# A change to a kernel

A Trainium2 kernel in raw Bass. Each change is traced through the code before it is run; then its result is given, and at the end why.

## The inputs

From the reference program:

~~~python
D_MODEL = 1024
BATCH = 1
SEQ = 512
DEPTH = 1
DEC_BATCH = 8
DEC_SEQ = 1
PAST_LEN = 2048
PAGE_SIZE = 128
N_META = 16
GLA_HEADS = 4
GLA_DK = 64
GLA_DV = 128
GLA_LOWRANK = 16
GLA_GATE_TAU = 16.0
GLA_CHUNK = 64
SWA_HEADS = 8
SWA_KV_HEADS = 2
SWA_HEAD_DIM = 64
SWA_GROUP = SWA_HEADS // SWA_KV_HEADS
WINDOW = 128
SWA_BLOCK = 128
NUM_BUCKETS = 32
MAX_DISTANCE = 128
N_EXPERTS = 32
TOP_K = 4
D_FF = 1024
SWIGLU_ALPHA = 1.702
SWIGLU_LIMIT = 7.0
MOE_BLOCK = 128
RMS_EPS = 1e-6
GLA_QK = GLA_HEADS * GLA_DK
GLA_V = GLA_HEADS * GLA_DV
SWA_Q = SWA_HEADS * SWA_HEAD_DIM
SWA_KV = SWA_KV_HEADS * SWA_HEAD_DIM
MIX_WIDTH = GLA_V + SWA_Q
IN_SIZES = (GLA_QK, GLA_QK, GLA_V, GLA_V, GLA_LOWRANK, SWA_Q, SWA_KV, SWA_KV)
D_IN = GLA_QK * 2 + GLA_V * 2 + GLA_LOWRANK + SWA_Q + SWA_KV * 2
kernel_name = "hymba_gla_swa_sink_moe_step"
_drawn_inputs = setup_inputs
def setup_inputs(seed: int = 0) -> dict:
    key = jax.random.key(seed)
    ks = iter(jax.random.split(key, 32))
    f32 = jnp.float32
    def nrm(shape, scale=1.0):
        return jax.random.normal(next(ks), shape, f32) * scale
    def gain(shape):
        return 1.0 + nrm(shape, 0.1)
    return {
        "x_prompt": nrm((BATCH, SEQ, D_MODEL)),
        "x_sample": nrm((DEC_BATCH, DEC_SEQ, D_MODEL)),
        "state_gla": nrm((DEPTH, DEC_BATCH, GLA_HEADS, GLA_DK, GLA_DV)),
        "cache_swa_k": nrm((DEPTH, DEC_BATCH, WINDOW, SWA_KV_HEADS, SWA_HEAD_DIM)),
        "cache_swa_v": nrm((DEPTH, DEC_BATCH, WINDOW, SWA_KV_HEADS, SWA_HEAD_DIM)),
        "meta_tokens": nrm((N_META, D_MODEL)),
        "rel_bias_table": nrm((NUM_BUCKETS, SWA_HEADS), 0.5),
        "g_mix": gain((DEPTH, D_MODEL)),
        "w_in": nrm((DEPTH, D_MODEL, D_IN), D_MODEL ** -0.5),
        "w_a_up": nrm((DEPTH, GLA_LOWRANK, GLA_QK), GLA_LOWRANK ** -0.5),
        "b_a": nrm((DEPTH, GLA_QK), 0.1),
        "g_gla_out": gain((DEPTH, GLA_DV)),
        "g_swa_out": gain((DEPTH, SWA_Q)),
        "attn_sinks": nrm((DEPTH, SWA_HEADS), 0.5),
        "w_out": nrm((DEPTH, MIX_WIDTH, D_MODEL), MIX_WIDTH ** -0.5),
        "g_ffn": gain((DEPTH, D_MODEL)),
        "w_router": nrm((DEPTH, D_MODEL, N_EXPERTS), D_MODEL ** -0.5),
        "b_router": nrm((DEPTH, N_EXPERTS), 0.01),
        "w_up": nrm((DEPTH, N_EXPERTS, D_MODEL, 2 * D_FF), D_MODEL ** -0.5),
        "b_up": nrm((DEPTH, N_EXPERTS, 2 * D_FF), 0.01),
        "w_down": nrm((DEPTH, N_EXPERTS, D_FF, D_MODEL), D_FF ** -0.5),
        "b_down": nrm((DEPTH, N_EXPERTS, D_MODEL), 0.01),
        "g_final": gain((D_MODEL,)),
    }
def setup_inputs(seed=0):
    import zlib
    import numpy as np
    out = dict(_drawn_inputs(seed))
    spreads = {}
    factors = {'attn_sinks': 8.0, 'b_up': 8.0, 'b_down': 8.0}
    for name, (base, spread) in spreads.items():
        noise = np.random.default_rng([zlib.crc32(name.encode()), seed]).standard_normal(out[name].shape)
        drawn = base * np.exp(spread * noise) if base else spread * noise
        out[name] = jnp.asarray(drawn.astype(out[name].dtype))
    for name, factor in factors.items():
        out[name] = (out[name] * factor).astype(out[name].dtype)
    return out
~~~

## The kernel

This version passes the check below. Parts that the changes do not touch are left out, as marked.

~~~python
import math
from contextlib import ExitStack
import concourse.bass as bass
from concourse import mybir
F32 = mybir.dt.float32
F32R = mybir.dt.float32r
BF16 = mybir.dt.bfloat16
I32 = mybir.dt.int32
U32 = mybir.dt.uint32
ALU = mybir.AluOpType
ACT = mybir.ActivationFunctionType
AX = mybir.AxisListType.X
P = 128
D = 1024
KT = D // P
SEQ, META, NS = 512, 16, 8
SMALL = META + NS
PT = SEQ // P
NTILE = PT + 1
T = SMALL + SEQ
HALF = T // 2
TOK = SEQ + NS
GH, DK, DV, LOWRANK, CHUNK = 4, 64, 128, 16, 64
QH, KVH, HD, WIN = 8, 2, 64, 128
NE, TOPK, FF = 32, 4, 1024
# ... lines 26 to 35 left out
SUB = 64
MAXBLK = NE + TOK * TOPK // SUB + 1
EARLY_TILES = PT
BLKS = MAXBLK + 3
EXTRA = (TOK - 1) // SUB
FAR = 65536.0
ROUND = 12582912.0
UNIT = 2048
# ... lines 44 to 49 stand in the diff
SLOT = [9, 11, 10, 5, 6, 0, 1, 2, 3, 4, 7, 8]
def moe_layer(nc, x_prompt, x_sample, state_gla, cache_k, cache_v, meta, bias_tab, g_mix, w_in, w_a_up, b_a,
              g_gla, g_swa, sinks, w_out, g_ffn, w_router, b_router, w_up, b_up, w_down, b_down, g_final,
# ... lines 53 to 60 left out
    with ExitStack() as ctx:
        def sem(name):
            return ctx.enter_context(nc.semaphore(name))
        base = (nc.sbuf_base + 31) // 32 * 32
# ... lines 65 to 78 left out
        END = room - 64
        keep = Region(KEEP0, END)
        ident = keep("ident", [P, P])
        slots_row = keep("slots_row", [P, P])
        bias_cols = keep("bias_cols", [P, NE, 3 * COLS])
        pos_table = keep("pos_table", [P, NTILE, NE])
        gates = keep("gates", [P, NTILE, TOPK])
# ... lines 86 to 92 stand in the diff
        slot_value = keep("slot_value", [P, NTILE, TOPK])
# ... lines 94 to 99 stand in the diff
        R = Region(RAW0, SPL0)
        raw = R("raw", [P, UPB, UNIT])
        R = Region(SPL0, SPL0 + KT * T * 4)
        x_rows = R("x_rows", [P, HF])
        xT = R("xT", [P, UPU, SUB])
        aT = R("aT", [P, DNU, 2, SUB])
        aT_last = R("aT_last", [P, DNU, 2, SUB])
        act_g = R("act_g", [P, HF])
        act_s = R("act_s", [P, HF])
        act_l = R("act_l", [P, HF])
        y_rows = R("y_rows", [P, HF])
# ... lines 111 to 116 stand in the diff
        t_diag = R("t_diag", [P, NTILE, 2, P])
        t_eps = R("t_eps", [P, 1])
# ... lines 119 to 122 left out
        t_shift = R("t_shift", [P, NTILE])
        t_rank = R("t_rank", [P, NTILE, TOPK])
# ... lines 125 to 130 stand in the diff
        S = Region(spare_at, R.at)
        lst = S("lst", [P, 3, BLKS])
# ... lines 133 to 137 left out
        LAST_DOWN = SLOT[0:DNU]
# ... lines 139 to 144 left out
        R = Region(RAW0, SPL0)
# ... lines 146 to 152 left out
        R = Region(SPL0, KEEP0)
# ... lines 154 to 164 left out
        B = Region(gla0 + 3 * 2 * T * 4, R.at)
# ... lines 166 to 174 left out
        B = Region(R.at, R.at + NS * 2 * DV * 4)
# ... lines 176 to 192 left out
        before = R("before", [P, P], BF16)
# ... lines 194 to 206 left out
        B = Region(SPL0, SPL0 + KT * T * 4)
        a_gla = B("a_gla", [P, GH, P])
        B.at += UPU * SUB * 4
        blk_diag = B("blk_diag", [BLKS, 3, BLKS])
        lg_parts = B("lg_parts", [P, P])
# ... lines 212 to 217 stand in the diff
        B = Region(RAW0, w_ab_end)
        w_out_sb = B("w_out_sb", [P, KT, D])
        xr = B("xr", [P, D])
        B = Region(w_c0, x_at)
# ... lines 222 to 231 left out
        B = Region(x_at + D * 4, SPL0)
# ... lines 233 to 245 left out
        B = Region(tables_at, SPL0 + KT * T * 4)
# ... lines 247 to 251 left out
        key = B("key", [P, NE])
# ... lines 253 to 265 left out
        ps = ctx.enter_context(nc.psum_tensor("ps", [P, 8, 512], F32))
        ld_x = [sem(f"ld_x{t}") for t in range(NTILE)]
        ld_win = [sem(f"ld_win_{c}") for c in "abcd"]
        ld_tables, ld_gmix, ld_small, ld_biases = sem("ld_tables"), sem("ld_gmix"), sem("ld_small"), sem("ld_biases")
# ... lines 270 to 293 left out
        h2T_psum, h2T_ready, part_psum, part_copied, lg_psum, top_ready, gate_exp, routed = (
            sem("h2T_psum"), sem("h2T_ready"), sem("part_psum"), sem("part_copied"), sem("lg_psum"), sem("top_ready"), sem("gate_exp"), sem("routed"))
        pos_psum, over_made, over_psum, table_made = sem("pos_psum"), sem("over_made"), sem("over_psum"), sem("table_made")
        order_made, order_psum = sem("order_made"), sem("order_psum")
        mixer_left = sem("mixer_left")
# ... lines 299 to 304 stand in the diff
        hit_ready, list_psum, idx_ready, gathered = sem("hit_ready"), sem("list_psum"), sem("idx_ready"), sem("gathered")
        dests_made, lists_psum, lists_ready = sem("dests_made"), sem("lists_psum"), sem("lists_ready")
        y_free, x_held = sem("y_free"), sem("x_held")
        xT_ready, x0_psum = sem("xT_ready"), sem("x0_psum")
# ... lines 309 to 316 left out
        ld_gfinal, t_summed, t_root, t_y, t_stored = sem("ld_gfinal"), sem("t_summed"), sem("t_root"), sem("t_y"), sem("t_stored")
        dve_own, act_own, pool_own = sem("dve_own"), sem("act_own"), sem("pool_own")
# ... lines 319 to 332 left out
        class Own:
            def __init__(self, eng, s, start=0):
                self.eng, self.s, self.start, self.n = eng, s, start, 0
            def step(self, ins):
                ins.then_inc(self.s, 1)
                self.n += 1
                return ins
            def settle(self):
                self.eng.wait_ge(self.s, self.start + self.n)
            def do(self, ins):
                self.step(ins)
                self.settle()
# ... lines 345 to 351 left out
        def block_count(e):
            return e.value_load(NB_ROW, min_val=NE + 1, max_val=MAXBLK)
        def scattered_blocks(e):
# ... lines 355 to 360 stand in the diff
            at = slice(b, b + 1) if isinstance(b, int) else bass.ds(b, 1)
            return e.value_load(blk_row[0:1, at], min_val=0, max_val=NE - 1)
        def is_new(e, b):
            at = slice(BLKS + b, BLKS + b + 1) if isinstance(b, int) else bass.ds(b + BLKS, 1)
            return e.value_load(blk_row[0:1, at], min_val=0, max_val=1)
        def column(b):
            return slice(b, b + 1) if isinstance(b, int) else bass.ds(b, 1)
        FIRST_BANKS, TURN_BANKS = (3, 2), ((0, 1), (7, 5), (7, 5))
        POS_BANK, ORDER_BANK, TABLE_AT = 4, 6, 2 * NE
# ... lines 370 to 373 left out
        def _(pool):
            own = Own(pool, pool_own)
# ... lines 376 to 403 left out
            for t in range(NTILE):
                first = SEQ - META if t == 0 else P * (t - 1)
# ... lines 406 to 425 left out
            pool.drain().then_inc(mixer_left, 1)
# ... lines 427 to 429 left out
            pool.sem_inc(y_free, 1)
            pool.wait_ge(h2_stored, 16 * EARLY_TILES)
            pool.wait_ge(slots_cleared, CLEARED)
# ... lines 433 to 438 stand in the diff
                    pool.wait_ge(x0_psum, 2 * b)
                elif not (isinstance(b, int) and b == 0):
                    pool.wait_ge(x_held, b - 1)
                if o is not None:
# ... lines 443 to 449 stand in the diff
                pool.wait_ge(y_ready, b + 2)
                pool.sem_inc(rows_asked, 1)
                pool.indirect_dma_start(slot_halves, bass.IndirectOffsetOnAxis(ap=out_idx[:, 0:1], axis=0),
                                        y_rows[:], None, bounds_check=last_out,
                                        oob_is_err=False).then_inc(scattered, 16)
            gather(0)
# ... lines 456 to 465 stand in the diff
            last = scattered_blocks(pool)
            with pool.Fori(2, last) as b:
# ... lines 468 to 471 left out
                pool.sem_inc(y_free, 1)
                scatter(b - 1, o)
                assert o.n == COPIES
            last = scattered_blocks(pool)
# ... lines 476 to 478 left out
            pool.sem_inc(y_free, 1)
        @block.sync
        def _(sp):
            def load_up(e, j, cond):
                src = w_up[0, column(e)].rearrange("a (p c) n -> c p (a n)", c=UPU)[j]
                if cond is None:
                    sp.dma_start(raw[:, SLOT[j], :], src).then_inc(landed[j], 16)
# ... lines 486 to 491 stand in the diff
                    sp.dma_start(raw[:, SLOT[UPU + j], :], src).then_inc(landed[UPU + j], 16)
# ... lines 493 to 499 stand in the diff
            for i in range(PT):
                sp.dma_start(x_sb[:, 1 + i, :], x_prompt[0, P * i:P * i + P, :]).then_inc(ld_x[1 + i], 16)
            for c, (dst, c0, c1) in enumerate(((w_a_cols, GA, SV), (w_b_cols, 0, GV), (w_c_cols, GV, GA), (w_d_cols, SV, DIN))):
                sp.dma_start(dst[:], w_in[0, :, c0:c1].rearrange("(k p) n -> p k n", p=P)).then_inc(ld_win[c], 16)
            for q in range(4):
                quad = slice(NE * q, NE * q + NE)
                half = slice(HF * (q // 2), HF * (q // 2) + HF)
                sp.dma_start(b_stage[quad, 0:2, :], b_up[0].rearrange("e (a n) -> e a n", a=2)[:, :, half]).then_inc(ld_biases, 16)
                sp.dma_start(b_stage[quad, 2, :], b_down[0][:, half]).then_inc(ld_biases, 16)
            sp.dma_start(states[:], state_gla[0].rearrange("b (r h) k v -> (h k) b r v", h=2)).then_inc(ld_sample, 16)
            sp.wait_ge(hT_psum, 2 * NTILE)
            for src, dst in ((cache_k, k_s), (cache_v, v_s)):
                for j0, j1 in ((0, WIN - 16), (WIN - 16, WIN - 1)):
                    sp.dma_start(dst[j0:j1, :, :], src[0, :, j0 + 1:j1 + 1].rearrange("b j g d -> j b (g d)")).then_inc(ld_sample, 16)
# ... lines 514 to 541 left out
            sp.dma_start(g_ffn_bc[:], g_ffn[0:1, :].to_broadcast([P, D])).then_inc(ld_attn, 16)
# ... lines 543 to 550 left out
            for t in range(NTILE):
                n, lo = (NS, META) if t == 0 else (P, 0)
                first = SEQ if t == 0 else P * (t - 1)
                if t == PT:
# ... lines 555 to 559 left out
                    load_up(0, 2, None)
                    sp.wait_ge(pv_psum, PT)
# ... lines 562 to 567 stand in the diff
                sp.wait_ge(h2_ready, t + 1)
                if t == PT:
                    sp.wait_ge(slots_cleared, CLEARED)
# ... lines 571 to 593 stand in the diff
                                 slot_dram[TOPK * SEQ:TOPK * (SEQ + NS), HF * i:HF * i + HF]).then_inc(t_loaded[0], 16)
            def load_last_down(e, j):
                src = w_down[0, column(e)].rearrange("a (p c r) n -> c p (a r n)", c=DNU, r=2)[j]
                sp.wait_ge(up_used, UPU * sent + (UPU + j + 1))
                sp.dma_start(raw[:, LAST_DOWN[j], :], src).then_inc(last_down_landed[j], 16)
            def unit_is_free(j):
                if j < UPU:
                    sp.wait_ge(up_used, UPU * sent + (UPU + j + 1))
                else:
                    sp.wait_ge(dn_used, DNU * nb + (j - UPU + 1))
# ... lines 604 to 610 left out
            e_dn = expert(sp, nb - 1)
# ... lines 612 to 625 left out
        def _(act):
            own = Own(act, act_own)
            with nc.allow_non_contiguous_dma(reason="columns of small tables"):
# ... lines 629 to 631 left out
                act.dma_start(vec_rows[KT:KT + GH, :], g_gla[0:1, :].to_broadcast([GH, P])).then_inc(ld_gmix, 16)
# ... lines 633 to 645 left out
            act.sem_inc(skew_filled, 1)
            act.wait_ge(w_a_cleared, 2)
            with nc.allow_non_contiguous_dma(reason="columns of small tables"):
# ... lines 649 to 652 left out
                act.dma_start(sink_bc[:], sinks[0:1, :].to_broadcast([P, QH])).then_inc(ld_small, 16)
# ... lines 654 to 656 left out
            def copy_colp(n):
                name = COLP[n // 2][0]
                half = slice(HALF * (n % 2), HALF * (n % 2) + HALF)
                src = ps[:, n % 4, 0:HALF]
# ... lines 661 to 675 left out
                act.activation(dst, src, func, **kw).then_inc(colp_copied, 1)
# ... lines 677 to 704 left out
            act.sem_inc(gv_copied, 1)
            act.sem_inc(sig_made, 1)
            act.sem_inc(sv_copied, 1)
# ... lines 708 to 739 left out
            def move_pT(t):
                for q in range(4):
                    g, part = q // 2, q % 2
# ... lines 743 to 865 left out
        def _(dve):
# ... lines 867 to 1002 left out
            def take_gla(t):
                r = rows[t]
                bank = 2 if t else 0
# ... lines 1006 to 1009 left out
                for i in range(2):
                    dve.tensor_copy(dst[0:r, 0:D // 2].rearrange("p (h v) -> p h v", h=GH)[:, i:GH:2, :],
                                    ps[0:r, bank + i, 256:512].rearrange("p (h v) -> p h v", h=2)).then_inc(o_copied, 1)
            def scores(t):
# ... lines 1014 to 1029 left out
                dve.sem_inc(max_ready, 1)
            def take_attention(t):
# ... lines 1032 to 1041 left out
                dve.sem_inc(pv_copied, 1)
            def gla_variance(t):
                r = rows[t]
                scratch = a_gla[0:r].rearrange("p h q -> p (h q)") if t else var_small[:]
                src = mix if t else mix_small
# ... lines 1047 to 1049 left out
            def variances(t):
                r = rows[t]
                scratch = a_gla[0:r].rearrange("p h q -> p (h q)") if t else var_small[:]
                src = mix if t else mix_small
# ... lines 1054 to 1058 left out
                dve.sem_inc(m_var, 1)
            def make_mix(t):
# ... lines 1061 to 1070 left out
                dve.sem_inc(mix_ready, 1)
            def take_mixT(t, halves):
                r = rows[t]
                for hf in halves:
                    dve.wait_ge(mixT_psum, 2 * t + hf + 1)
                    if t:
                        dve.wait_ge(part_psum, t)
# ... lines 1078 to 1080 left out
            def residual(t):
# ... lines 1082 to 1094 left out
                dve.sem_inc(x2_var, 1)
# ... lines 1096 to 1101 left out
            def choose(t):
                r = rows[t]
                dve.wait_ge(lg_psum, t + 1)
# ... lines 1105 to 1109 left out
                dve.sem_inc(top_ready, 1)
            def route(t):
# ... lines 1112 to 1122 left out
                dve.sem_inc(routed, 1)
# ... lines 1124 to 1135 left out
            def compare(at, tiles=NTILE):
                everywhere = [P, tiles, 2, SUB]
                dve.tensor_tensor(hit[:, 0:tiles], slots_row[:, 1:SUB + 1].unsqueeze(1).unsqueeze(1).to_broadcast(everywhere),
                                  at.unsqueeze(3).to_broadcast(everywhere),
# ... lines 1140 to 1149 stand in the diff
                                              m_keep[:, 0:EARLY_TILES, 0:1], ALU.add, ALU.mult))
                step(dve.tensor_scalar(early_pad[:], ps[:, 0, EARLY_TILES:EARLY_TILES + 1], float(SUB), -1.0, ALU.min, ALU.mult))
                settle()
# ... lines 1153 to 1181 left out
            for t in range(NTILE):
# ... lines 1183 to 1197 left out
                if t + 2 < NTILE:
                    mask_gla(t + 2)
# ... lines 1200 to 1208 stand in the diff
                do(dve.scalar_tensor_tensor(own_pos[:], bc(start, 1, [P, NTILE, NE]), float(SUB), pos_table[:], ALU.mult, ALU.add))
                do(dve.tensor_tensor(own_pos_k[:], chosen[:], bc(own_pos[:], 2, [P, NTILE, TOPK, NE]), ALU.mult))
                do(dve.tensor_reduce(dest[:], own_pos_k[:], AX, ALU.add))
                do(dve.tensor_scalar(dest_block[:], dest[:], 1.0 / SUB, -0.5 - 0.5 / SUB, ALU.mult, ALU.add))
                do(dve.tensor_scalar(dest_block[:], dest_block[:], ROUND, -ROUND, ALU.add, ALU.add))
                do(dve.scalar_tensor_tensor(dest_slot[:], dest_block[:], -float(SUB), dest[:], ALU.mult, ALU.add))
            def placements(k):
# ... lines 1216 to 1220 left out
                dve.sem_inc(dests_made, 1)
            def lists():
                dve.wait_ge(lists_psum, 1)
                told = ps[:, 5, P:P + BLKS]
                real, token, row = lst[:, 0], lst[:, 1], lst[:, 2]
                step(dve.tensor_scalar(real, told, 0.0, -(FAR + 1.0), ALU.is_gt, ALU.mult))
                do(dve.tensor_scalar(token, told, 0.5 / TOPK, -0.5, ALU.mult, ALU.add))
                step(dve.scalar_tensor_tensor(out_idx_all[:], told, far_half[:], real, ALU.add, ALU.add))
                do(dve.tensor_scalar(token, token, ROUND, -ROUND, ALU.add, ALU.add))
                do(dve.tensor_scalar(row, token, 2.0, far_half[:], ALU.mult, ALU.add))
                do(dve.scalar_tensor_tensor(row_idx_all[:], row, 1.0, real, ALU.add, ALU.add))
                dve.sem_inc(lists_ready, 1)
# ... lines 1233 to 1256 left out
            do(dve.scalar_tensor_tensor(key[:], slots_row[:, 0:NE], 2.0, key_many[:], ALU.mult, ALU.subtract))
            step(dve.tensor_scalar(key_many[:], key_many[:], weight[:, 0:1], 0.5, ALU.mult, ALU.add))
            do(dve.tensor_scalar(key[:], key[:], weight[:, 1:2], None, ALU.mult))
# ... lines 1260 to 1266 stand in the diff
            do(dve.tensor_reduce(own_cols[:], own_pair[:], AX, ALU.add))
            do(dve.tensor_scalar(blocks_ahead[:], key[0:NE, :], own_cols[:, 0:1], own_cols[:, 1:2], ALU.is_gt, ALU.mult))
            dve.sem_inc(order_made, 1)
# ... lines 1270 to 1284 left out
            settle()
            dve.sem_inc(over_made, 1)
            dve.wait_ge(over_psum, 1)
# ... lines 1288 to 1299 stand in the diff
                dve.wait_ge(up_used, UPU * b + UPU)
                dve.tensor_scalar(act_g[:], ps[:, banks[0], :], LIMIT, None, ALU.min).then_inc(g_ready, 1)
                dve.tensor_scalar(act_l[:], ps[:, banks[1], :], LIMIT, -LIMIT, ALU.min, ALU.max).then_inc(up_read, 1)
# ... lines 1303 to 1307 left out
            def turn(dst_at, src_at, done):
                for side in range(2):
                    for group in range(2):
                        rows_in = slice(SUB * side + 32 * group, SUB * side + 32 * group + 32)
                        for parity in range(2):
# ... lines 1313 to 1322 stand in the diff
                dve.wait_ge(a_ready, b + 1)
                turn(lambda p, group: dst[p, :, :, 32 * group:32 * group + 32],
                     lambda p, parity: act_g[p].rearrange("p (q r c t) -> p q c t r", q=2, c=DNU, t=2)[:, parity], aT_ready)
# ... lines 1326 to 1333 left out
            def gate_hits(o, b, side):
# ... lines 1335 to 1342 left out
                dve.tensor_tensor(t_hit[:, :, side], t_hit[:, :, side], bc(t_gate[:], 2, [P, NTILE, SUB]),
# ... lines 1344 to 1351 stand in the diff
            dve.wait_ge(down_staged, 2)
            pick_columns(own, expert(dve, 2), 0)
# ... lines 1354 to 1380 stand in the diff
            dve.sem_inc(xT_ready, 16)
            step, do, settle = own.step, own.do, own.settle
            gate_hits(own, last - 1, 0)
# ... lines 1384 to 1390 left out
            dve.wait_ge(aT_ready, 8 * last)
# ... lines 1392 to 1394 left out
            def last_norm(t):
# ... lines 1396 to 1398 left out
                dve.wait_ge(ld_gfinal, 16)
                dve.scalar_tensor_tensor(t_x2[t][0:r, :], t_x2[t][0:r, :], t_stat[0:r, t, 2:3], g_final_bc[0:r, :], ALU.mult,
                                         ALU.mult).then_inc(t_y, 1)
            def weigh_slots(t):
# ... lines 1403 to 1412 left out
                if t in SEEDED:
                    dve.sem_inc(t_summed, 1)
            def add_products(t):
# ... lines 1416 to 1418 left out
                dve.sem_inc(t_summed, 1)
# ... lines 1420 to 1432 left out
        def _(pe):
# ... lines 1434 to 1455 left out
            def column_product(n):
# ... lines 1457 to 1464 left out
                if name == "ga":
                    for k in range(KT):
                        part = slice(32 * (k % 4), 32 * (k % 4) + 32)
# ... lines 1468 to 1505 left out
            def state_products(p):
# ... lines 1507 to 1510 left out
                for c in ((0,) if p == 0 else (2 * p - 1, 2 * p)):
                    t, r0, n = (0, 0, META) if c == 0 else (p, CHUNK * ((c - 1) % 2), CHUNK)
                    for h in range(GH):
                        part, pair = head(h)
# ... lines 1515 to 1535 left out
            for b in range(NS):
                for h in range(GH):
                    part, pair = head(h)
# ... lines 1539 to 1602 left out
            def gla_weights(t):
                pe.wait_ge(max_ready, t)
                a, z = cols[t]
                for h in range(GH):
                    part, pair = head(h)
                    ins = mm(ps[:, 2 + h % 2, P * pair:P * pair + P], kd[part, pair, a:z], qd[part, pair, a:z], start=True, stop=True)
                ins.then_inc(a_psum, 1)
            def unread(n):
                for i in range(n):
                    mm(ps[:, 7, :], ident[:], t_x2[1][:, 0:4 * P], start=True, stop=True)
            def gla(t):
# ... lines 1614 to 1619 left out
                for pair in range(2):
                    for h in (2 * pair, 2 * pair + 1):
                        mm(ps[:, 2 + h % 2, o_at(h)], a_gla[:, h, :], gv[:, t, DV * h:DV * h + DV], start=True, stop=False,
                           skip_group_check=True)
                    for odd, c in ((0, 0), (1, 1), (0, 1), (1, 0)):
                        part = slice(DK * odd, DK * odd + DK)
# ... lines 1626 to 1656 left out
            def mix_out(t):
                r = rows[t]
                src = mix if t else mix_small
# ... lines 1660 to 1707 left out
            def router(t):
# ... lines 1709 to 1713 left out
                ins.then_inc(part_psum, 1)
            def sum_parts(t):
                r = rows[t]
                pe.wait_ge(part_copied, t + 1)
                mm(ps[0:r, 7, 256:256 + NE], lg_parts[:, 0:r], sum_ident[:], start=True, stop=True).then_inc(lg_psum, 1)
# ... lines 1719 to 1727 left out
            def find(b, tiles=NTILE):
                pe.wait_ge(hit_ready, b + 1)
                for t in range(tiles):
                    ins = mm(ps[:, 5, 0:4], hit[:, t].rearrange("p u s -> p (u s)"), slot_cols[:, t, :], start=(t == 0),
                             stop=(t == tiles - 1))
                ins.then_inc(list_psum, 1)
# ... lines 1734 to 1737 left out
            def turn_rows(b):
                pe.wait_ge(gathered, 16 * b + 16)
                for a in range(2):
# ... lines 1741 to 1752 stand in the diff
                    pe.wait_ge(up_seeded, 1)
                if j in (0, 4):
                    pe.wait_ge(xT_ready, 8 + 2 * j)
                pe.wait_ge(landed[j], 32)
                up_products(j, xT_first, FIRST_BANKS)
# ... lines 1758 to 1788 left out
                    ins = mm(dst, before[:], m_keep[:, t, :], start=(t == 0), stop=True)
# ... lines 1790 to 1802 stand in the diff
                   stop=True).then_inc(over_psum, 1)
            def up(b):
                pe.wait_ge(up_seeded, b + 1)
                pe.wait_ge(xT_ready, 16 * b + 16)
                for j in range(UPU):
                    pe.wait_ge(landed[j], 16 * b + 16)
# ... lines 1809 to 1839 stand in the diff
                                     raw[:, units[j], D * r + HF * i:D * r + HF * i + HF], start=False,
                                     stop=(j == DNU - 1 and r == 1), skip_group_check=True)
                    ins.then_inc(dn_used, 1)
# ... lines 1843 to 1848 left out
                ins.then_inc(hitT_psum, 1)
# ... lines 1850 to 1859 stand in the diff
            nb = block_count(pe)
            with pe.Fori(3, nb) as b:
                up(b)
                down(b - 1, aT, SLOT[UPU:])
# ... lines 1864 to 1870 stand in the diff
                for n in range(2):
                    for k in ON_TENSOR[t]:
# ... lines 1873 to 1882 left out
            def small_slots():
                pe.wait_ge(t_loaded[0], 32)
                for n in range(2):
                    half = slice(SUB * n, SUB * n + NS * TOPK)
                    mm(ps[0:SMALL, pair_bank(0) + n, :], small_hitT[half, :], t_small[half, :], start=False, stop=False,
                       skip_group_check=True)
# ... lines 1889 to 1929 left out
~~~

## The check

Each version is built for the chip and then run in the instruction-level simulator with its race detector on. The run must end, and the outputs must be finite and agree with the reference within bounds. A version can fail by a data race, a semaphore race, a deadlock, NaN or inf, wrong values, a read of memory that it has not written, or a refusal by the build. The simulator fills memory that was never written with NaN and refuses most reads of bytes that still belong to an earlier tile.

## Change 1, to the kernel above

~~~diff
--- before.py
+++ after.py
@@ -44,6 +44,8 @@
 COLS = D // 2 // 32
 UPU, DNU = 8, 4
 UPB = UPU + DNU
+AHEAD = 3
+BY_LANDING = list(range(AHEAD, UPU)) + list(range(AHEAD))
 HF = D // 2
 SQRT_HD = HD ** -0.5
 NVEC = 2 * KT + 2
@@ -86,7 +88,7 @@
         up_cols = keep("up_cols", [P, 2 * COLS])
         down_cols = keep("down_cols", [P, COLS])
         blk_start = keep("blk_start", [P, BLKS])
-        blk_row = keep("blk_row", [1, 2 * BLKS + 3], I32)
+        blk_row = keep("blk_row", [1, 2 * BLKS + 4], I32)
         hit = keep("hit", [P, NTILE, 2, SUB], BF16)
         shifted = keep("shifted", [P, NTILE])
         slot_cols = keep("slot_cols", [P, NTILE, 4], BF16)
@@ -94,6 +96,7 @@
         found = keep("found", [P, 1])
         far_half = keep("far_half", [P, 1])
         row_idx = keep("row_idx", [P, 1], I32)
+        row_idx_fourth = keep("row_idx_fourth", [P, 1], I32)
         out_idx = keep("out_idx", [P, 1], I32)
         out_idx_all = keep("out_idx_all", [P, BLKS], I32)
         row_idx_all = keep("row_idx_all", [P, BLKS], I32)
@@ -111,6 +114,7 @@
         R = Region(SPL0 + KT * T * 4, WORK0 - 4 * D)
         x_hold = R("x_hold", [P, HF])
         xT_first = R("xT_first", [P, UPU, SUB])
+        ahead_at = R.at
         y_pair = R("y_pair", [P, 2, HF])
         g_final_bc = R("g_final_bc", [P, D])
         t_sq = R("t_sq", [P, D])
@@ -125,6 +129,7 @@
         t_gate = R("t_gate", [P, NTILE])
         t_hit = R("t_hit", [P, NTILE, 2, SUB])
         t_hitT = R("t_hitT", [P, NTILE, P])
+        assert ahead_at + AHEAD * UNIT * 4 <= R.at
         own_pos = R("own_pos", [P, NTILE, NE])
         spare_at = R.at
         own_pos_k = R("own_pos_k", [P, NTILE, TOPK, NE])
@@ -212,6 +217,7 @@
         tables_at = B.at
         B = Region(gla0, gla0 + 3 * 2 * T * 4)
         gla_state = B("gla_state", [P, 9, 2, DV])
+        ahead = nc.alloc_sbuf_tensor_at("ahead", [P, AHEAD, UNIT], F32, offset=base + ahead_at)
         chosen = nc.alloc_sbuf_tensor_at("chosen", [P, NTILE, TOPK, NE], F32, offset=base + chosen_at)
         assert chosen_at + NTILE * TOPK * NE * 4 <= R.at
         k_diag = Region(RAW0, RAW0 + UNIT * 4)("k_diag", [SMALL, NS, 2 * P])
@@ -299,6 +305,7 @@
         slots_cleared, CLEARED = ld_tables, 4 * 16
         hits_made, hitT_psum, hitT_copied = cols_made, vec_psum, vec_ready
         banks_written = skew_psum
+        ahead_landed, AHEAD_LANDED = ld_biases, 8 * 16
         landed = [sem(f"landed{j}") for j in range(UPB)]
         rows_asked = weights_asked = sem("asked")
         up_used, dn_used = sem("up_used"), sem("dn_used")
@@ -355,6 +362,8 @@
             return e.value_load(blk_row[0:1, 2 * BLKS + 1:2 * BLKS + 2], min_val=NE, max_val=MAXBLK - 1)
         def sent_blocks(e):
             return e.value_load(blk_row[0:1, 2 * BLKS + 2:2 * BLKS + 3], min_val=NE - 1, max_val=MAXBLK - 2)
+        def second_is_other(e):
+            return e.value_load(blk_row[0:1, 2 * BLKS + 3:2 * BLKS + 4], min_val=0, max_val=1)
         def expert(e, b):
             if isinstance(b, int) and b == 0:
                 return 0
@@ -433,6 +442,7 @@
             last_row = pool.to_reg(2 * TOK - 1)
             last_out = pool.to_reg(2 * TOK * TOPK - 1)
             def gather(b, o=None):
+                idx = row_idx_fourth if isinstance(b, int) and b == 3 else row_idx
                 if o is None:
                     pool.wait_ge(idx_ready, b + 1)
                 if isinstance(b, int) and b in (1, 2, 3):
@@ -443,7 +453,7 @@
                     o.do(pool.tensor_copy(row_idx[:], row_idx_all[:, column(b)]))
                 pool.sem_inc(rows_asked, 1)
                 pool.indirect_dma_start(x_rows[:], None, xn_halves,
-                                        bass.IndirectOffsetOnAxis(ap=row_idx[:, 0:1], axis=0),
+                                        bass.IndirectOffsetOnAxis(ap=idx[:, 0:1], axis=0),
                                         bounds_check=last_row, oob_is_err=False).then_inc(gathered, 16)
             def scatter(b, o):
                 o.do(pool.tensor_copy(out_idx[:], out_idx_all[:, column(b)]))
@@ -456,10 +466,10 @@
             pool.wait_ge(h2_stored, 16 * NTILE)
             gather(1)
             gather(2)
+            gather(3)
             pool.wait_ge(mixer_left, 4)
             pool.wait_ge(lists_ready, 1)
             nb = block_count(pool)
-            gather(3, own)
             pool.wait_ge(slots_cleared, CLEARED)
             scatter(0, own)
             before_loop = own.n
@@ -486,6 +496,9 @@
                 else:
                     sp.sem_inc(weights_asked, 1)
                     sp.dma_start(raw[:, SLOT[j], :], src, cond=cond).then_inc(landed[j], 16)
+            def load_ahead(e, j, cond):
+                src = w_up[0, column(e)].rearrange("a (p c) n -> c p (a n)", c=UPU)[j]
+                sp.dma_start(ahead[:, j, :], src, cond=cond).then_inc(ahead_landed, 16)
             def load_down(e, j, cond):
                 src = w_down[0, column(e)].rearrange("a (p c r) n -> c p (a r n)", c=DNU, r=2)[j]
                 if cond is None:
@@ -493,7 +506,7 @@
                 else:
                     sp.sem_inc(weights_asked, 1)
                     sp.dma_start(raw[:, SLOT[UPU + j], :], src, cond=cond).then_inc(landed[UPU + j], 16)
-            for j in range(UPU):
+            for j in range(UPB):
                 sp.sem_inc(landed[j], 16)
             sp.dma_start(x_sb[0:META, 0, :], meta).then_inc(ld_x[0], 16)
             sp.dma_start(x_sb[META:SMALL, 0, :], x_sample.rearrange("b s d -> (b s) d")).then_inc(ld_x[0], 16)
@@ -562,6 +575,8 @@
                     load_up(0, 3, None)
                     sp.wait_ge(mixT_psum, 2 * NTILE)
                     load_up(0, 4, None)
+                    for j in range(AHEAD):
+                        load_ahead(1, j, None)
                     sp.wait_ge(out_psum, NTILE)
                     for j in range(5, UPU):
                         load_up(0, j, None)
@@ -571,23 +586,45 @@
                 sp.dma_start(xn_dram[first:first + n, :], h2[lo:lo + n, :]).then_inc(h2_stored, 16)
                 if t < PT:
                     sp.dma_start(xr[:], x_prompt[0, P * t:P * t + P, :]).then_inc(ld_xr, 16)
+            for j in range(2):
+                load_down(0, j, None)
+            sp.wait_ge(part_psum, NTILE)
             sp.wait_ge(h2_stored, 16 * NTILE)
             sp.wait_ge(caches_stored, 2 * 16)
-            sp.wait_ge(lg_psum, NTILE)
-            for j in range(DNU):
+            for j in range(2, DNU):
                 load_down(0, j, None)
+            def load_downs(b):
+                e_dn, new_dn = expert(sp, b - 1), is_new(sp, b - 1)
+                for j in range(DNU):
+                    sp.wait_ge(dn_used, DNU * b + (j + 1))
+                    load_down(e_dn, j, new_dn)
             sp.wait_ge(table_made, 1)
+            e_up, new_up = expert(sp, 2), is_new(sp, 2)
+            other = second_is_other(sp)
+            sp.wait_ge(ahead_landed, AHEAD_LANDED + 16 * AHEAD)
+            for n, j in enumerate(range(AHEAD, UPU)):
+                sp.wait_ge(up_used, UPU + n + 1)
+                load_up(e_up, j, new_up)
+                if n < AHEAD:
+                    sp.sem_inc(landed[n], 16)
+                    load_ahead(e_up, n, other)
+            e_up, new_up = expert(sp, 3), is_new(sp, 3)
+            for n, j in enumerate(range(AHEAD)):
+                sp.wait_ge(up_used, 2 * UPU - AHEAD + n + 1)
+                load_up(e_up, j, None)
+            for n, j in enumerate(range(AHEAD, UPU)):
+                sp.wait_ge(up_used, 2 * UPU + n + 1)
+                load_up(e_up, j, new_up)
+            load_downs(3)
+            sp.wait_ge(up_used, 3 * UPU)
+            sp.dma_start(g_final_bc[:], g_final.rearrange("(a n) -> a n", a=1).to_broadcast([P, D])).then_inc(ld_gfinal, 16)
             nb = block_count(sp)
-            sp.dma_start(g_final_bc[:], g_final.rearrange("(a n) -> a n", a=1).to_broadcast([P, D])).then_inc(ld_gfinal, 16)
-            with sp.Fori(2, nb) as b:
+            with sp.Fori(4, nb) as b:
                 e_up, new_up = expert(sp, b), is_new(sp, b)
-                e_dn, new_dn = expert(sp, b - 1), is_new(sp, b - 1)
                 for j in range(UPU):
                     sp.wait_ge(up_used, UPU * b + (j + 1 - UPU))
                     load_up(e_up, j, new_up)
-                for j in range(DNU):
-                    sp.wait_ge(dn_used, DNU * b + (j + 1))
-                    load_down(e_dn, j, new_dn)
+                load_downs(b)
             def load_small():
                 for i in range(2):
                     sp.dma_start(t_small[SUB * i:SUB * i + NS * TOPK, :],
@@ -1140,10 +1177,11 @@
                                   ALU.is_equal).then_inc(hit_ready, 1)
             def indices(b):
                 dve.wait_ge(list_psum, b + 1)
-                if b:
+                if b in (1, 2):
                     dve.wait_ge(gathered, 16 * b)
                 do(dve.tensor_reduce(found[:], ps[:, 5, 0:4], AX, ALU.add))
-                dve.tensor_scalar(row_idx[:], found[:], far_half[:], None, ALU.add).then_inc(idx_ready, 1)
+                dve.tensor_scalar((row_idx_fourth if b == 3 else row_idx)[:], found[:], far_half[:], None,
+                                  ALU.add).then_inc(idx_ready, 1)
             def early_list():
                 dve.wait_ge(pos_psum, 1)
                 step(dve.scalar_tensor_tensor(early_pos[:].unsqueeze(2), ps[:, 0, 0:EARLY_TILES].unsqueeze(2), 1.0,
@@ -1200,9 +1238,10 @@
                 if t == PT - 1:
                     early_list()
                     stage_first()
-            def find_third():
-                e = expert(dve, 2)
-                do(dve.tensor_scalar(shifted[:].unsqueeze(2), pos_table[:, :, column(e)], blk_start[:, 2:3], None, ALU.subtract))
+            def find_rows(b):
+                e = expert(dve, b)
+                do(dve.tensor_scalar(shifted[:].unsqueeze(2), pos_table[:, :, column(e)], blk_start[:, column(b)], None, ALU.subtract))
+                dve.wait_ge(list_psum, b)
                 compare(shifted[:].unsqueeze(2))
             def destinations():
                 start = ps[:, ORDER_BANK, 0:NE]
@@ -1260,7 +1299,9 @@
             do(dve.tensor_tensor(key_many[:], key_many[:], key[:], ALU.subtract))
             do(dve.tensor_tensor(key_many[:], key_many[:], many, ALU.mult))
             do(dve.tensor_tensor(key[:], key[:], key_many[:], ALU.add))
-            do(dve.memset(key[:, 0:1], -1.0))
+            step(dve.memset(key[:, 0:1], -1.0))
+            step(dve.memset(key[:, 1:2], -0.5))
+            settle()
             step(dve.tensor_tensor(own_pair[:, 0, :], key[0:NE, :], ident[0:NE, 0:NE], ALU.mult))
             step(dve.tensor_tensor(own_pair[:, 1, :], blk_count[0:NE, :], ident[0:NE, 0:NE], ALU.mult))
             settle()
@@ -1288,12 +1329,14 @@
             step(dve.tensor_copy(blk_start[:], ps[:, ORDER_BANK, TABLE_AT + 2 * BLKS:TABLE_AT + 3 * BLKS]))
             step(dve.tensor_copy(blk_row[0:1, 0:2 * BLKS], ps[0:1, ORDER_BANK, TABLE_AT:TABLE_AT + 2 * BLKS]))
             step(dve.tensor_copy(blk_row[0:1, 2 * BLKS:2 * BLKS + 1], blk_cols[0:1, 3:4]))
+            step(dve.tensor_scalar(blk_row[0:1, 2 * BLKS + 3:2 * BLKS + 4], ps[0:1, ORDER_BANK, TABLE_AT + 2:TABLE_AT + 3], 1.0, None,
+                                   ALU.not_equal))
             for i in (1, 2):
                 step(dve.tensor_scalar(blk_row[0:1, 2 * BLKS + i:2 * BLKS + i + 1], blk_cols[0:1, 3:4], -float(i), None, ALU.add))
             settle()
             dve.sem_inc(table_made, 1)
             dve.sem_inc(mixer_left, 1)
-            find_third()
+            find_rows(2)
             dve.wait_ge(mixer_left, 4)
             dve.wait_ge(slots_cleared, CLEARED)
             def clamp(b, banks=(0, 1)):
@@ -1313,10 +1356,14 @@
                             rows_out = slice(SUB * side + 32 * parity, SUB * side + 32 * parity + 32)
                             dve.transpose(dst_at(rows_out, group), src_at(rows_in, parity)).then_inc(done, 1)
             def turn_x(b, part):
-                early = 6
-                first, last = ((0, early), (early, UPU))[part]
+                if isinstance(b, int) and b == 3:
+                    first, last = ((AHEAD, UPU), (0, AHEAD))[part]
+                    used = (UPU - AHEAD, UPU)[part]
+                else:
+                    first, last = ((0, 6), (6, UPU))[part]
+                    used = last
                 dve.wait_ge(x_held, b)
-                dve.wait_ge(up_used, UPU * b + (last - UPU))
+                dve.wait_ge(up_used, UPU * b + (used - UPU))
                 turn(lambda p, group: xT[p, first:last, 32 * group:32 * group + 32],
                      lambda p, parity: x_hold[p].rearrange("p (q r c) -> p q c r", q=2, c=UPU)[:, parity, first:last], xT_ready)
             def turn_a(b, dst):
@@ -1344,8 +1391,11 @@
                                   ALU.mult).then_inc(hits_made, 1)
             clamp(0, FIRST_BANKS)
             indices(2)
+            find_rows(3)
             swiglu(own, 0)
             turn_a(0, aT)
+            indices(3)
+            destinations()
             dve.wait_ge(aT_ready, 8)
             clamp(1)
             dve.wait_ge(up_staged, 2)
@@ -1354,27 +1404,30 @@
             dve.wait_ge(up_seeded, 2)
             stage_up().then_inc(up_staged, 1)
             swiglu(own, 1)
-            destinations()
             for k in range(TOPK):
                 placements(k)
-            lists()
-            before_loop = own.n
-            last = scattered_blocks(dve)
-            with dve.Fori(2, last) as b:
-                STEPS = 3
-                o = Own(dve, dve_own, b * STEPS + (before_loop - 2 * STEPS))
+            def third_round(o, b, ahead_of_stage):
                 dve.wait_ge(dn_used, DNU * b + DNU)
                 turn_a(b - 1, aT)
+                if ahead_of_stage:
+                    lists()
                 stage(o, b)
                 turn_x(b + 1, 0)
                 dve.wait_ge(aT_ready, 8 * b)
                 clamp(b)
                 turn_x(b + 1, 1)
                 swiglu(o, b)
+            third_round(own, 2, True)
+            before_loop = own.n
+            last = scattered_blocks(dve)
+            with dve.Fori(3, last) as b:
+                STEPS = 3
+                o = Own(dve, dve_own, b * STEPS + (before_loop - 3 * STEPS))
+                third_round(o, b, False)
                 assert o.n == STEPS, o.n
             last = scattered_blocks(dve)
             nb = block_count(dve)
-            own = Own(dve, dve_own, last * STEPS + (before_loop - 2 * STEPS))
+            own = Own(dve, dve_own, last * STEPS + (before_loop - 3 * STEPS))
             dve.wait_ge(dn_used, DNU * last + DNU)
             turn_a(last - 1, aT)
             stage(own, last)
@@ -1741,12 +1794,13 @@
                     for c in range(4):
                         ins = pe.transpose(ps[0:SUB, TURN_BANKS[b][a], P * c:P * c + P], x_rows[:, 4 * a + c:HF:UPU], ident[:])
                     ins.then_inc(x0_psum, 1)
-            def up_products(j, rows_in, banks):
+            def up_products(j, rows_in, banks, unit=None, at_end=UPU - 1):
+                weights = raw[:, SLOT[j], :] if unit is None else unit
                 for bank in range(2):
                     for i in range(2):
                         c = FF * bank + HF * i
-                        ins = mm(ps[SUB * i:SUB * i + SUB, banks[bank], :], rows_in[:, j, :],
-                                 raw[:, SLOT[j], c:c + HF], start=False, stop=(j == UPU - 1), skip_group_check=True)
+                        ins = mm(ps[SUB * i:SUB * i + SUB, banks[bank], :], rows_in[:, j, :], weights[:, c:c + HF], start=False,
+                                 stop=(j == at_end), skip_group_check=True)
                 ins.then_inc(up_used, 1)
             def first_up(j):
                 if j == 0:
@@ -1790,13 +1844,12 @@
             ins.then_inc(pos_psum, 1)
             first_up(5)
             find(1)
-            for j in range(6, UPU):
-                first_up(j)
             mark_written((0, 1))
+            first_up(6)
+            unread(2)
             pe.wait_ge(order_made, 1)
             mm(ps[:, ORDER_BANK, 0:NE], ones_f[0:NE, :], blocks_ahead[:], start=True, stop=True).then_inc(order_psum, 1)
-            turn_rows(1)
-            pe.drain().then_inc(mixer_left, 1)
+            first_up(7)
             def table():
                 pe.wait_ge(over_made, 1)
                 mm(ps[:, ORDER_BANK, TABLE_AT:TABLE_AT + 3 * BLKS], ones_f[:], blk_diag[:].rearrange("p a b -> p (a b)"), start=True,
@@ -1809,31 +1862,37 @@
                     up_products(j, xT, (0, 1))
             def second_up():
                 pe.wait_ge(up_seeded, 2)
-                for j in range(UPU):
-                    if j in (0, 2):
-                        pe.wait_ge(xT_ready, 24 + 4 * j)
-                    if j == 2:
-                        find(2)
-                    up_products(j, xT, (0, 1))
-                    if j == 6:
+                pe.wait_ge(xT_ready, 32)
+                for n, j in enumerate(BY_LANDING):
+                    if n in (1, 3):
+                        find(2 + n // 2)
+                    up_products(j, xT, (0, 1), at_end=BY_LANDING[-1])
+                    if n == 6:
+                        pe.wait_ge(idx_ready, 4)
                         turn_rows(2)
             def third_up():
                 pe.wait_ge(up_seeded, 3)
-                for j in range(UPU):
-                    if j in (0, 4):
-                        pe.wait_ge(xT_ready, 40 + 2 * j)
-                    pe.wait_ge(landed[j], 48)
-                    up_products(j, xT, (0, 1))
-                    if j == 4:
+                pe.wait_ge(xT_ready, 48)
+                for n, j in enumerate(BY_LANDING):
+                    if n == 2:
+                        down(0, aT, SLOT[UPU:], range(DNU // 2, DNU))
+                    if j == 0:
+                        pe.wait_ge(ahead_landed, AHEAD_LANDED + 2 * 16 * AHEAD)
+                    if j < AHEAD:
+                        up_products(j, xT, (0, 1), ahead[:, j, :], at_end=BY_LANDING[-1])
+                    else:
+                        pe.wait_ge(landed[j], 48)
+                        up_products(j, xT, (0, 1), at_end=BY_LANDING[-1])
+                    if n == 3:
                         place()
-            def down(b, aT, units, at_last=False):
+            def down(b, aT, units, which=range(DNU), at_last=False):
                 pe.wait_ge(down_seeded, b + 1)
                 pe.wait_ge(aT_ready, 8 * b + 8)
-                for j in range(DNU):
+                for j in which:
                     if at_last:
                         pe.wait_ge(last_down_landed[j], LAST_DOWN_LANDED)
                     else:
-                        pe.wait_ge(landed[UPU + j], 16 * b + 16)
+                        pe.wait_ge(landed[UPU + j], 32 if isinstance(b, int) and b == 0 else 16 * b + 16)
                     for r in range(2):
                         for i in range(2):
                             ins = mm(ps[SUB * i:SUB * i + SUB, 2, :], aT[:, j, r, :],
@@ -1850,10 +1909,13 @@
             def turn_small():
                 pe.wait_ge(small_made, 1)
                 pe.transpose(ps[:, 4, P:P + SMALL], small_hit[0:SMALL, :], ident[0:SMALL, 0:SMALL])
+            unread(1)
+            table()
+            turn_rows(1)
+            pe.drain().then_inc(mixer_left, 1)
             pe.sem_inc(dn_used, 2 * DNU)
-            table()
             second_up()
-            down(0, aT, SLOT[UPU:])
+            down(0, aT, SLOT[UPU:], range(DNU // 2))
             third_up()
             down(1, aT, SLOT[UPU:])
             pe.wait_ge(table_made, 1)
@@ -1864,7 +1926,7 @@
             turn_small()
             turn_hits()
             mark_written((pair_bank(3), pair_bank(3) + 1))
-            down(nb - 1, aT_last, LAST_DOWN, True)
+            down(nb - 1, aT_last, LAST_DOWN, at_last=True)
             def rest_slots(t):
                 r = rows[t]
                 pe.wait_ge(t_rest_loaded[t], T_REST)
~~~

### Trace

1. Hunks in order.
   - Constants: `AHEAD = 3`; `BY_LANDING` = 3,4,5,6,7,0,1,2.
   - Memory: `blk_row` gains one word; new `row_idx_fourth`; new `ahead` [P,3,2048], laid over `y_pair`, `g_final_bc` and the `t_*` tiles.
   - Semaphores: `ahead_landed` is `ld_biases`, base 128; all twelve `landed` are pre-incremented.
   - Pool: `gather(3)` moves before the lists.
   - SP: `load_ahead`, early `load_down`, blocks 2 and 3 peeled, loop from 4, later `g_final_bc`.
   - DVE: `indices`, `find_rows`, `key[:,1:2]`, the `blk_row` word that `second_is_other` reads, `turn_x`, earlier `destinations`, block 2 peeled.
   - PE: `mark_written`, `table` and `turn_rows(1)` move, and `unread` calls are added; `second_up` and `third_up` reorder; `down(0)` is split.

2. Size of `ahead`: 3*2048*4 = 24576 bytes. The printed tiles `y_pair`, `g_final_bc`, `t_sq` and `t_diag` give 4096*3+5120 = 17408. `t_eps`, `t_shift`, `t_rank` and `t_gate` add 192, each rounded up to a multiple of 32 by `Region`, and `t_hit` and `t_hitT` 2560 each, making 22720. Left-out lines 119 to 122 must supply 1856 more for the assert. Those lines decide it, so this is open.

3. Up weights, by `landed`. Pre-increment 16, block 0 load 32, and `first_up` waits 32. Block 1 reuses expert 0.
   - Block 2, units 3..7: SP waits `up_used` 9..13. `second_up` consumes 3,4,5,6,7 in that order, so each wait frees exactly its unit. The load gives 48, and `third_up` waits 48.
   - Units 0..2 get `sem_inc(landed[n], 16)`, also 48; their earlier DMA had landed, since `first_up` waited 32 before `up_used` could exceed 8.
   - Block 3, units 0..2: waits 14, 15, 16 match the last three of `second_up`. Units 3..7: waits 17..21 match `third_up`. All reach 64, and `up(3)` waits 64.
   - Loop b=4 waits 25 and gives 80, which `up(4)` wants. The closing iteration nb-1 follows the same formula.

4. Does `ahead` hold the right expert? The first loads take expert 1 and give 128+48 = 176, which SP waits for. `other` is `not_equal(table[2], 1.0)`; when it is 1, units are reloaded from `expert(sp, 2)`. The conditional DMAs bring 224, and PE waits 128+96. If block 2 is still expert 0, `is_new` is 0, raw units 3..7 remain expert 0 and `ahead` is reloaded with expert 0. Block 3 reloads units 0..2 unconditionally, because raw still holds block 0's. The values agree in both cases.

5. Does `g_final_bc` overwrite `ahead`? It lies within it, but `sp.wait_ge(up_used, 3 * UPU)` comes first; 24 means `third_up` has finished. Before `load_ahead`, SP has waited `mixT_psum` 2*NTILE. Mixer buffers at those addresses, and when `t_eps` is written, are left out.

6. Down weights. Pre-increment 16, load 32; `down(0)` waits 32. `down(1)` also waits 32 and uses the same expert 0, replacing the load that `is_new` would have skipped. `load_downs(3)` loads `expert(2)` after `dn_used` 13..16: initial 8, `down(0)` to 12, `down(1)` to 16. It gives 48, which `down(2)` waits for. The sequence holds.

7. Early `load_down(0, 0..1)` writes slots 3 and 4, bytes 24576..40960 of RAW. `w_out_sb` fills 0..32768 and `xr` 32768..36864. SP has waited `out_psum` NTILE and the last `h2_ready`, so both were read. Slots 7 and 8 keep the `h2_stored` and `caches_stored` waits; `lg_psum` becomes `part_psum`, enough if the only late reader there is the router. The location of `sum_ident` is left out.

8. Bank 5 and `hit` with the fourth list.
   - DVE runs `indices(2)`, then `find_rows(3)`. `wait_ge(list_psum, 3)` means `find(2)` has read `hit`. The new compare makes `hit_ready` 4, so `find(3)` writes bank 5 only after DVE settled its read.
   - `turn_rows(2)` waits `idx_ready` 4 before writing banks 7 and 5, so list 3 has been read.
   - `found` is rewritten in `indices(3)` without a `gathered` wait. The previous reader is an earlier DVE instruction, with settled DVE work between. The Trainium skill's VectorE page calls the queue's DRAIN no fence for read-after-write; here a later write follows an earlier read, and the wait in that settled DVE work covers the read.

9. Gathers. `gather(3)` waits `idx_ready` 4 and `x0_psum` 6, so PE has read `x_rows`; its index has its own tile. The later Pool copy into `row_idx` follows gather 2's completion, since `x0_psum` 6 needs `gathered` 48.

10. Is there a cycle? `find(2)` needs `hit_ready` 3, already sent. `indices(2)` needs `find(2)`, and `find(3)` then needs `find_rows(3)`. `indices(3)` follows `swiglu(own, 0)` and `turn_a(0, aT)`, which need ACT only, not unit 2 of `second_up`. `table()` now precedes `turn_rows(1)`; DVE sends `over_made` before its `mixer_left` 4 wait. No printed cycle.

11. Splitting `down(0)`. Units 2 and 3 run at n==2 of `third_up`, after its `up_seeded` 3 and `xT_ready` 48 waits. DVE overwrites `aT` only after `dn_used` 12, so data is safe. If ACT waited for `dn_used` 12 before seeding block 2 or copying its rows, a cycle would form. The ACT order is left out. DVE sends `stage_up` before its own `dn_used` wait, so it does not block the seed.

12. `xT` reuse under the new order. `turn_x(3)` writes units 3..7 after `up_used` 21 and 0..2 after 24: right for `third_up`. For block 2, PE turns rows at n==6 with unit 2 still unread. The copier into `xT` sits in left-out ACT lines. If its first half (units 0..3) relied on fewer than 16 `up_used`, it would race with unit 2; a wait for 16 is safe. The printed lines do not show which.

13. DVE counts. Block 2 is peeled, `before_loop` is taken after it, and `b * STEPS + (before_loop - 3 * STEPS)` equals `before_loop` at b=3; the tail uses the same base. `lists()` waits for `place()` at n==3, after `down(0)` at n==2, so no cycle.

14. Other PE moves. `unread(2)` writes bank 7 after the routing reads of it, and `turn_rows(1)` overwrites it in PE order. `mark_written((0, 1))` follows `first_up(4)`'s `xT_ready` 16, so banks 0 and 1 have been copied out. `destinations` reads bank 6 columns 0..31, whose data `table` leaves, since the Trainium skill's PSUM page says `first_mm` clears bits, not data.

15. Key order: -1 and -0.5 place experts 0 and 1 first, given non-negative other keys; both memsets settle before `own_pair`.

16. Weighing: every printed count, unit order and buffer reuse agrees. The riskiest new access is block 3's rows replacing `xT` under the rotated order, closed by `used = (UPU - AHEAD, UPU)[part]`. The remaining risk is left-out ACT work: the block 2 copy into `xT` (a race) or its order against `dn_used` (a cycle). The forecast is a pass, with moderate confidence.

Verdict before the run: it passes the check (chance of passing: 60 in 100).

### Result

The version passed the check.

## Why change 1 passed

A near version failed with a data race:

~~~text
RaceCondition: Single-core race (core 0)
WRITE(xT_71) without proper synchronization with prior op READ(xT_71) which is PE instruction #1187, but this WRITE is only synchronized with PE instructions through #1183.
Prior Instruction I-4532 :  PE Matmult out=[dt.float32@ps_set+262656:[[4096, 64], [1, 512]]] in=[dt.float32@ahead_155_set+3584:[[6144, 128], [1, 512]], dt.float32@xT_71_set+64:[[512, 128], [1, 64]]] start_tensor_calc=False stop_tensor_calc=False tile_size=(128, 64) tile_position=(0, 64)  update:S[up_used]++1
[cut]
~~~

From that version to this one:

~~~diff
--- before.py
+++ after.py
@@ -1357,8 +1357,12 @@
                             dve.transpose(dst_at(rows_out, group), src_at(rows_in, parity)).then_inc(done, 1)
             def turn_x(b, part):
-                early = 6
-                first, last = ((0, early), (early, UPU))[part]
+                if isinstance(b, int) and b == 3:
+                    first, last = ((AHEAD, UPU), (0, AHEAD))[part]
+                    used = (UPU - AHEAD, UPU)[part]
+                else:
+                    first, last = ((0, 6), (6, UPU))[part]
+                    used = last
                 dve.wait_ge(x_held, b)
-                dve.wait_ge(up_used, UPU * b + (last - UPU))
+                dve.wait_ge(up_used, UPU * b + (used - UPU))
                 turn(lambda p, group: xT[p, first:last, 32 * group:32 * group + 32],
                      lambda p, parity: x_hold[p].rearrange("p (q r c) -> p q c r", q=2, c=UPU)[:, parity, first:last], xT_ready)
~~~

The place most easily broken is block 3's rows entering `xT` while block 2's products still read it. `third_up` reads units in `BY_LANDING` order 3,4,5,6,7,0,1,2, raising `up_used` to 17..24. The special case for `b == 3` follows that order: units 3..7 are written after 24+(5-8) = 21, and units 0..2 after 24. `used = (UPU - AHEAD, UPU)[part]` keeps it right. `third_round(own, 2, True)` passes the integer 3, so the case applies. Later blocks use `up`, in order 0..7, where the old split fits.

The near version kept `early = 6`: it wrote units 0..5 after `up_used` 22, when only 3,4,5,6,7,0 were done. Its message names READ instruction #1187 with `xT` offset 64 (unit 1) and `ahead` offset 3584 = 2048+1536, the last of unit 1's four products. Synchronization reached only #1183, four earlier, likely the last product of unit 0. The write is likely the first `turn_x(3, 0)` transpose that touches unit 1.

The rule comes from the message and the code: a semaphore count protects a tile only if the consumer's order makes that count cover every unit overwritten.

On a chip. No chip run of this version is shown, and a pass in the simulator leaves that open.

The trace in hindsight. The forecast was right. Step 12 decided it: units "3..7 after `up_used` 21 and 0..2 after 24" is exactly what separates this version from the racing one. The pass settles, for the simulator, step 2's assert (at least 1856 further bytes from left-out lines), step 11's feared ACT cycle and step 12's doubt about the block 2 copy into `xT`. Steps 5, 7 and 14 also leaned on left-out buffer uses, and step 15 assumed non-negative keys.

To carry over. When a change reorders the units a loop consumes, re-derive each overwrite's slice and semaphore threshold from the new order, because a threshold that counted a prefix under the old order no longer covers the same units.
